# A change to a kernel

A Trainium2 kernel in raw Bass. Each change is traced through the code before it is run; then its result is given, and at the end why.

## The inputs

From the reference program:

~~~python
D_MODEL = 1024
BATCH = 1
SEQ = 256
DEPTH = 1
CHUNK = 64
Q_BLOCK = 128
TOKEN_BLOCK = 128
EPS = 1e-6
SB_HEADS = 8
SB_HEAD_DIM = 64
SB_WIDTH = SB_HEADS * SB_HEAD_DIM
MLA_HEADS = 8
MLA_NOPE_DIM = 64
MLA_ROPE_DIM = 32
MLA_QK_DIM = MLA_NOPE_DIM + MLA_ROPE_DIM
MLA_V_DIM = 64
MLA_Q_RANK = 384
MLA_KV_RANK = 256
MLA_WIDTH = MLA_HEADS * MLA_V_DIM
ROPE_THETA = 10000.0
MIX_WIDTH = SB_WIDTH + MLA_WIDTH
IN_SPLITS = (SB_WIDTH, 2 * SB_WIDTH, 3 * SB_WIDTH,
             3 * SB_WIDTH + MLA_Q_RANK,
             3 * SB_WIDTH + MLA_Q_RANK + MLA_KV_RANK)
IN_PROJ_WIDTH = 3 * SB_WIDTH + MLA_Q_RANK + MLA_KV_RANK + MLA_ROPE_DIM
PEER_HEADS = 8
PEER_N_KEYS = 128
PEER_N_EXPERTS = PEER_N_KEYS * PEER_N_KEYS
PEER_KEY_DIM = 256
PEER_HALF_DIM = PEER_KEY_DIM // 2
PEER_TOPK = 16
DEPTH_2 = 2
GRID_W = 64
CTX_LEN = 256
FOURIER_WIDTH = D_MODEL // 4
FOURIER_GROUPS = 4
FOURIER_GROUP_DIM = FOURIER_WIDTH // FOURIER_GROUPS
DIFF_WIDTH = D_MODEL - FOURIER_WIDTH
def setup_inputs(seed=0):
    out = dict(first_inputs(seed))
    for name, value in second_inputs(seed + 1).items():
        if name != "x":
            out[name + "_2"] = value
    return out
def setup_inputs(seed=0):
    import zlib
    import numpy as np
    out = dict(_drawn_inputs(seed))
    spreads = {}
    factors = {'cq_norm': 5.559,
     'ckv_norm': 3.715,
     'q_norm': 4.879,
     'k_norm': 4.94,
     'sb_out_norm': 4.996,
     'mla_out_norm': 5.003,
     'ffn_norm': 8.0,
     'peer_w_q': 4.932,
     'peer_sub_keys': 4.917,
     'peer_u': 5.431,
     'peer_v': 4.919,
     'mix_norm_g_2': 2.792,
     'ev_lambda_q2_2': 8.0,
     'ev_lambda_k2_2': 8.0,
     'ev_subln_g_2': 25.98,
     'od_pw1_b_2': 43.292,
     'od_dw_b_2': 34.499,
     'od_ln_g_2': 91.336,
     'od_ln_b_2': 200.0,
     'od_pw2_b_2': 156.907,
     'ada_b_2': 3.474,
     'ffn_norm_g_2': 8.0,
     'ev_lambda_q1_2': 6.025,
     'ev_lambda_k1_2': 3.77}
    for name, (base, spread) in spreads.items():
        noise = np.random.default_rng([zlib.crc32(name.encode()), seed]).standard_normal(out[name].shape)
        drawn = base * np.exp(spread * noise) if base else spread * noise
        out[name] = __import__('jax').numpy.asarray(drawn.astype(out[name].dtype))
    for name, factor in factors.items():
        out[name] = (out[name] * factor).astype(out[name].dtype)
    return out
~~~

## The kernel

This version passes the check below. Parts that the changes do not touch are left out, as marked.

~~~python
from contextlib import ExitStack
import numpy as np
import concourse.bass as bass
from concourse import mybir
ALU = mybir.AluOpType
ACT = mybir.ActivationFunctionType
F32 = mybir.dt.float32
F32R = mybir.dt.float32r
I32 = mybir.dt.int32
U32 = mybir.dt.uint32
AX = mybir.AxisListType
P = 128
T = 256
# ... lines 14 to 21 left out
NKEY, TOPK, PH = 128, 16, 8
J = 128
UT = J // 2
# ... lines 25 to 28 left out
CONV = 31
PADL = CONV // 2
PE_CONV = (3, 4, 5, 6, 7)
TAPG = -(-CONV // 4)
# ... lines 33 to 37 left out
NB = 4
LAMBDA_INIT = 0.2
FF_PEEL, FF_UNROLL, FF_LOOPS = 3, 4, 4
GB = 4
ROUND = 12582912.0
ADA_U = 32
IN_ORDER = (6, 7, 8, 0, 1, 2, 3, 4, 5)
def plan_tiles():
# ... lines 46 to 48 left out
    t += [("u", c) for c in range(J)]
    t += [("v", c) for c in range(J)]
# ... lines 51 to 53 left out
    for layer in range(2):
# ... lines 55 to 83 left out
def plan_groups():
# ... lines 85 to 105 left out
    g += [("uw", c) for c in range(UT, J)]
    g += [("g", c) for c in range(T // GB)]
# ... lines 108 to 124 left out
TILES = plan_tiles()
GROUPS = plan_groups()
TILE_NO = {name: n for n, name in enumerate(TILES)}
GROUP_NO = {name: n for n, name in enumerate(GROUPS)}
assert len(TILE_NO) == len(TILES) and len(GROUP_NO) == len(GROUPS)
IN_BANK = (5, 6, 9)
BY_LOGS = 6
NORM_CHUNKS = (8, 3, 2, 4, 4, 8, 8, 8, 8, 8, 8, 8, 8)
def squares_before(k):
    return sum((n + 1) // 2 for n in NORM_CHUNKS[:k])
BY_POOL = ("in", "pq", "u", "ek", "ev", "eq", "ef", "pw1", "a", "b")
# ... lines 136 to 143 stand in the diff
    return sum(by_pool(t) for t in TILES[:n])
def dve_no(n):
    return split_no(n) - pool_no(n)
def at(it, per, value, n):
    v = value(n)
    return v if it is None else it * (value(n + per) - v) + v
LAST_TILE = {("u", c): TILE_NO["u", 2 * c + 1] for c in range(UT // 2)}
LAST_TILE |= {("uw", c): TILE_NO["u", c] for c in range(UT, J)}
# ... lines 152 to 156 left out
LAST_TILE |= {("vs", q): TILE_NO["v", J - 1] for q in range(4)}
# ... lines 158 to 165 left out
PARAMS = [("attn_norm", 8), ("cq_norm", 3), ("ckv_norm", 2), ("sb_out_norm", 4), ("mla_out_norm", 4),
          ("ffn_norm", 8), ("ada_b", 96), ("mix_norm_g", 16), ("ffn_norm_g", 16), ("subln", 1),
          ("pw1_b", 16), ("dw_w", PE_CONV[0] * CONV), ("dw_p", len(PE_CONV) * TAPG * 4), ("dw_b", 8), ("ln_g", 8), ("ln_b", 8), ("pw2_b", 8),
          ("final_g", 8), ("cc", 16), ("lambdas", 4), ("q_norm", 96), ("k_norm", 96), ("fw", 128)]
CONSTS = [("ident", 128), ("iota", 128), ("ntri", 128), ("nones", 128),
          ("mask", ATT), ("invf", 16), ("eye32", 32)]
CONSTS2 = [("cos", T), ("sin", T), ("dc", 128), ("ds", 128), ("ct", 2 * T), ("nst", 2 * T)]
# ... lines 173 to 178 left out
def build(nc, d):
    with ExitStack() as ctx:
# ... lines 181 to 184 left out
        ring = sb("ring", [P, NS, SLOT])
        arena_at = -(-nc.sbuf_base // 32) * 32
        arena = sb("arena", [P, J * T])
# ... lines 188 to 195 left out
        fgh, fgl = (nc.alloc_sbuf_tensor_at(name, [P, 2, T], F32R, offset=arena_at + 4 * (J * T - n * 2 * T))
# ... lines 197 to 207 left out
        rT = sb("rT", [P, 4, T])
# ... lines 209 to 215 left out
        acc_all = ctx.enter_context(nc.psum_tensor("acc_all", [P, 2048], F32))
        acc = [acc_all[:, 512 * i:512 * (i + 1)] for i in range(4)]
# ... lines 218 to 222 left out
        ident, iota = con("ident"), con("iota")
        ntri, nones, mask = con("ntri"), con("nones"), con("mask")
        def cut(spec, base=0):
# ... lines 226 to 229 left out
            assert at <= J * T, at
# ... lines 231 to 256 left out
        a2 = cut([("qT", 4096), ("sc", 4096), ("cand", 2048), ("oh", 2048)], base=J * T // 2)
# ... lines 258 to 261 left out
        a2r = cut([("s", 256), ("iu", 256), ("i", 256), ("b", 128), ("bu", 128), ("ab", 256), ("au", 256),
                   ("out", TB * 384)], base=J * T // 2 + 12288)
# ... lines 264 to 269 left out
        oneA = sq[:, 0:2 * GB * P].rearrange("p (b g n) -> p b g n", b=2, g=GB)
        oneB = sq[:, 1024:1024 + 2 * GB * P].rearrange("p (b g n) -> p b g n", b=2, g=GB)
# ... lines 272 to 312 left out
        low_by_pool, low_by_dve = sem("low_by_pool"), sem("low_by_dve")
        tile_used = sem("tile_used")
# ... lines 315 to 357 left out
        rows_by_dve, rows_by_act, rows_by_pool = sem("rows_by_dve"), sem("rows_by_act"), sem("rows_by_pool")
        distances = sem("distances")
        ada_used = sem("ada_used")
# ... lines 361 to 386 left out
        def used(eng, n, it=None, per=0):
            eng.wait_ge(tile_used, at(it, per, split_no, n + 1))
        def split_high(n, it=None, per=0):
# ... lines 390 to 395 left out
        def split_low(eng, n, it=None, per=0):
            q = split_no(n)
            eng.wait_ge(high_ready, at(it, per, split_no, n) + 1)
            if q >= 2:
                eng.wait_ge(tile_used, at(it, per, split_no, n) - 1)
            mine = low_by_pool if by_pool(TILES[n]) else low_by_dve
            eng.tensor_tensor(wl[:, q % 2, :], ring[:, n % NS, :], wh[:, q % 2, :], ALU.subtract)\
                .then_inc(mine, 1)
        def low_ready(eng, n, it=None, per=0):
            if by_pool(TILES[n]):
# ... lines 406 to 408 left out
        def is_split(n):
            return n < len(TILES) and TILES[n][0] in BY_POOL + BY_DVE
# ... lines 411 to 425 left out
        def up_no(layer, f, it=None):
# ... lines 427 to 433 left out
            def do(self, ins):
                ins.then_inc(self.s, 1)
                self.n += 1
                self.eng.wait_ge(self.s, self.n)
        def over_ff(eng, step):
            for f in range(FF_PEEL):
                step(f)
            with eng.Fori(0, FF_LOOPS) as it:
                for i in range(FF_UNROLL):
                    step(FF_PEEL + i, it)
            for f in range(FF_PEEL + FF_UNROLL * FF_LOOPS, NF):
# ... lines 445 to 448 left out
        def _(sp):
# ... lines 450 to 453 left out
            def released(n, it=None, per=0):
                kind, c = TILES[n][0:2]
                if is_split(n):
                    low_ready(sp, n, it, per)
                elif kind == "sk":
                    full(sp, ("ss", 1, 2 * c + 1))
                elif kind == "wo" and c < 4:
                    sp.wait_ge(wo_first, c + 1)
                elif kind == "wo":
                    full(sp, ("wo", c - 4))
                else:
                    full(sp, (kind, c // 2))
            def load(n, it=None, per=0):
                name = TILES[n]
# ... lines 468 to 486 left out
            def load_ada(m, it=None):
                if m >= 2:
                    sp.wait_ge(ada_used, m - 1 if it is None else it * 2 + (m - 1))
# ... lines 490 to 497 left out
            while n < len(TILES):
                kind = TILES[n][0]
# ... lines 500 to 504 left out
                if kind == "u" and TILES[n][1] == NS:
# ... lines 506 to 510 left out
                elif kind == "u" and TILES[n][1] == UT:
# ... lines 512 to 515 left out
                elif kind == "v" and TILES[n][1] == NS:
                    full(sp, ("g", T // GB - 1))
                    load_ada(ADA_U)
                    load_ada(ADA_U + 1)
                    count = J // NS - 1
                    with sp.Fori(0, count) as it:
                        load_both(n, ADA_U + 2, it)
                    n += NS * count
                elif kind == "a" and TILES[n][2] == FF_PEEL:
                    with sp.Fori(0, FF_LOOPS) as it:
                        for i in range(3 * FF_UNROLL):
                            load(n + i, it, 3 * FF_UNROLL)
                    n += 3 * FF_UNROLL * FF_LOOPS
                else:
                    load(n)
                    n += 1
            for q in range(4):
# ... lines 533 to 536 left out
        def _(pe):
# ... lines 538 to 585 left out
            def features(ps, kind, c, src, chunks=(0, 1), ready=None):
                for m in chunks:
                    w = w8(tile(kind, 2 * c + m))
# ... lines 589 to 619 left out
            def split_features(kind, c, groups, turn=None, chunks=(0, 1)):
                banks = [(bank(name), parts) for name, parts in groups]
                for m in chunks:
                    split_product(TILE_NO[kind, 2 * c + m],
# ... lines 624 to 626 left out
            def split_tokens(tiles, width, blocks):
                at_k, starts = 0, range(0)
                for n in tiles:
                    per = SLOT // width
                    if n == tiles[0]:
                        first = {}
                        for q, (out, bank_no, parts, tb) in enumerate(blocks):
                            first.setdefault(bank_no, q * per)
                        starts = first.values()
# ... lines 636 to 653 left out
            def spread(bank_no, last=None):
                for k in range(4):
                    last = mm(acc[bank_no][:, k * P:(k + 1) * P],
                              csil[:, 4 * (bank_no % 2) + k, bank_no // 2:bank_no // 2 + 1].broadcast_to([P, P]), ident,
                              start=True, stop=True)
                return last
            def keep_busy(n):
                for _ in range(n):
                    mm(acc[3][:, 0:P], ones, ones, start=True, stop=True)
# ... lines 663 to 721 left out
            for i, new, one, two_, three, four in attention_rounds():
# ... lines 723 to 756 left out
                if four is not None:
# ... lines 758 to 760 left out
                    outputs(acc[3], lambda tb: vt[:, tb, four, :], two["PT"][:, four % 2, :], four).then_inc(mo_done, 1)
# ... lines 762 to 830 left out
            for c in range(T // GB):
                ps = bank(("g", c))
                pe.wait_ge(rows_by_dve, c + 1)
# ... lines 834 to 878 left out
            k0 = bank(("k", 0))
# ... lines 880 to 1053 left out
        def _(act):
            st = Steps(act, act_step)
            A = nc.scalar.activation
            def norm(k, src, n, waits, prev=None, piece_ready=None, gain=None, shift=None, first=None, first_at=0, second_at=2):
# ... lines 1058 to 1062 left out
                if shift is not None:
                    A(raw_h[:, :, T:T + 1], shift.unsqueeze(2), ACT.Copy).then_inc(shift_high, 1)
# ... lines 1065 to 1155 left out
            for c in IN_ORDER:
# ... lines 1157 to 1164 left out
                elif c < 4:
                    ins = A(sbk[:, 2 * c - 4:2 * c - 2, :], ps[:, :], ACT.Copy)
                elif c < 6:
                    ins = A(sbv[:, c - 4, :], ps[:, :], ACT.Copy)
                elif c == 6:
                    ins = A(cq[:, 0:2, :], ps[:, :], ACT.Copy)
                elif c == 7:
# ... lines 1172 to 1185 left out
                elif c == 8:
# ... lines 1187 to 1190 left out
                elif c == 0:
                    rootof(2)
                    latent_ready("uq")
                elif c == 1:
                    latent_ready("ukv")
            nc.scalar.preload_act_table_set("natural_log_exp_and_others")
            for i, new, one, two_, three, four in attention_rounds():
# ... lines 1198 to 1229 left out
                if three is not None and three % 2:
                    act.wait_ge(o_done, three + 1)
                    A(sbT[:, three // 2, :], acc[1][:, 0:T], ACT.Copy).then_inc(o_moved, 1)
# ... lines 1233 to 1235 left out
                if four is not None and four % 2:
                    act.wait_ge(mo_done, four + 1)
                    A(mlaT[:, four // 2, :], acc[3][:, 0:T], ACT.Copy).then_inc(mo_moved, 1)
# ... lines 1239 to 1242 left out
            norm(5, x[:, :, :], KC, [], prev=("norm", 4), piece_ready=lambda q: drained(act, ("wo", q)),
                 gain=par("ffn_norm"), first=TILE_NO["pq", 0], first_at=3, second_at=3)
# ... lines 1245 to 1264 left out
            def activate(it):
                for i in range(NB):
# ... lines 1267 to 1270 left out
                    used(act, n + 1, it, 2 * NB)
                    A(arena[:, bass.ds(it * (NB * 512) + i * 512, 512)], psr[b][:, :], ACT.Gelu).then_inc(bank_drained[b], 1)
            def gelu_pair(c, it=None):
                for n in (c, c + 1):
                    b, ub = use(GROUP_NO["uw", n], NB)
# ... lines 1276 to 1282 stand in the diff
                    if it is not None or is_split(n + 2):
                        split_high(n + 2, it, NB)
                    used(act, n, it, NB)
# ... lines 1286 to 1291 stand in the diff
                    activate(it)
                act.wait_ge(router_max, tb + 1)
                A(r_b[:, :, :], r_b[:, :, :], ACT.Exp).then_inc(router_exp, 1)
            for n in range(2):
                ps = full(act, ("rt", n))
                A(rT[:, 3, n * P:(n + 1) * P], ps[:, 2 * P:3 * P], ACT.Copy, scale=-1.0)
                drains(A(rT[:, 0:3, n * P:(n + 1) * P], ps[:, 0:3 * P].rearrange("p (q t) -> p q t", q=3), ACT.Copy),
                       ("rt", n))
            nc.scalar.preload_act_table_set("gelu_and_others")
# ... lines 1301 to 1308 stand in the diff
                    full(act, ("g", g_no - 2))
                mine = (0, GB - 1) if g_no % 2 else (GB - 1,)
                for g in mine:
                    ins = A(oneA[:, g_no % 2, g, :], iota, ACT.Abs, scale=-1.0, bias=rT[:, 0, t + g:t + g + 1])
                ins.then_inc(distances, 1)
                act.wait_ge(distances, g_no + 1)
                for g in mine:
                    row = oneA[:, g_no % 2, g, :]
                    ins = A(row, row, ACT.Relu, scale=rT[:, 3, t + g:t + g + 1], bias=rT[:, 2, t + g:t + g + 1])
# ... lines 1318 to 1325 stand in the diff
                a = j * T if it is None else it * (KC * T) + j * T
                part = arena[:, a:a + T] if it is None else arena[:, bass.ds(a, T)]
                A(hh[:, j % KC, :], part, ACT.Copy).then_inc(c_high, 1)
            for i in range(NB):
                drained(act, ("g", T // GB - 1 - i))
# ... lines 1331 to 1336 left out
            with act.Fori(0, J // KC - 1) as it:
                for j in range(KC):
                    step(j, it)
            for j in range(J - KC, J - 2):
                step(j)
            used(act, TILE_NO["v", J - 1])
# ... lines 1343 to 1346 left out
            norm(6, x[:, :, :], KC, [], prev=None, piece_ready=lambda q: drained(act, ("vt", q)),
                 gain=gsc[:, 1, :], shift=mod(0, 0), first=TILE_NO["eq", 0])
# ... lines 1349 to 1393 left out
            for s in range(4):
                A(vall[:, s, 0:512], acc[s][:, :], ACT.Copy).then_inc(values_in, 1)
            for what, i in diff_order():
# ... lines 1397 to 1406 left out
                elif what == "aT":
# ... lines 1408 to 1410 left out
                    A(aT[i // 2 % 2][:, :, (i % 2) * P:(i % 2 + 1) * P],
                      acc[i % 2][:, :].rearrange("p (s t) -> p s t", s=4), ACT.Copy).then_inc(aT_moved, 1)
                elif what == "o2":
                    act.wait_ge(o2_made, i + 1)
                    A(osq[:, i, :], acc[2][:, 0:T], ACT.Square)
                    A(oT[:, i, :], acc[2][:, 0:T], ACT.Copy).then_inc(o2_moved, 1)
            act.wait_ge(o_summed, H2)
            inverse_root(small[:, 20:32], small[:, 8:20], acc[3][:, 0:4 * H2:2], VD).then_inc(o_root, 1)
# ... lines 1419 to 1464 left out
            norm(8, x[:, :, :], KC, [(("rt2", 2), None)], prev=("norm", 7), piece_ready=lambda q: drained(act, ("eo", q)),
                 gain=gsc[:, 2, :], shift=mod(0, 3), first=TILE_NO["a", 0, 0], first_at=3, second_at=3)
# ... lines 1467 to 1469 left out
            norm(9, x[:, :, :], KC, [], prev=("norm", 8), piece_ready=added(0, 2),
                 gain=gsc[:, 3, :], shift=mod(1, 0), first=TILE_NO["pw1", 0])
# ... lines 1472 to 1494 left out
            def replicas(c):
# ... lines 1496 to 1498 left out
                for b in range(4):
                    act.wait_ge(rep_made, 4 * n + b + 1)
                    A(rep[:, n % 2, b, :], acc[b][:, 0:REPW], ACT.Copy).then_inc(rep_moved, 1)
            for what, c in conv_order():
                if what == "pw1":
                    gate_of(c)
                elif what == "rep":
                    replicas(c)
                elif what == "conv":
# ... lines 1508 to 1516 left out
            norm(11, x[:, :, :], KC, [], prev=("norm", 10), piece_ready=added(X_ADDS["ffn0"]),
                 gain=gsc[:, 4, :], shift=mod(1, 3), first=TILE_NO["a", 1, 0], first_at=3, second_at=3)
# ... lines 1519 to 1524 left out
        def _(dve):
            V = nc.vector
            st = Steps(dve, dve_step)
            TT, TS, STT = V.tensor_tensor, V.tensor_scalar, V.scalar_tensor_tensor
            def norm(k, n=D, out=None):
# ... lines 1530 to 1533 left out
                if k in IN_BANK:
                    TS(ms[:, :], ps[:, 0:T], 1.0 / n, EPS, ALU.mult, ALU.add).then_inc(mean_made, 1)
                    dve.wait_ge(root, k + 1)
                    V.reciprocal(rinv[:, :], rms[:, :]).then_inc(inverted, 1)
                    dve.wait_ge(inverted, IN_BANK.index(k) + 1)
                    return
                drains(TS(ms[:, :], ps[:, 0:T], 1.0 / n, EPS, ALU.mult, ALU.add), ("norm", k))
# ... lines 1541 to 1604 left out
            def modulate(src, dst, gain, shift, signal):
                n0 = st.n
                for c in range(0, KC, 2):
                    TT(dst[:, c:c + 2, :], src[:, c:c + 2, :], rinv[:, :].unsqueeze(1).broadcast_to([P, 2, T]), ALU.mult)\
                        .then_inc(dve_step, 1)
                    st.n += 1
                for c in range(KC):
                    dve.wait_ge(dve_step, n0 + c // 2 + 1)
                    ins = TS(dst[:, c, :], dst[:, c, :], gain[:, c:c + 1], shift[:, c:c + 1], ALU.mult, ALU.add)
# ... lines 1614 to 1617 left out
            V.memset(eps, EPS).then_inc(ones_made, 1)
            V.memset(ones, 1.0).then_inc(ones_made, 1)
            norm(0, out=acc[1][:, 0:T])
# ... lines 1621 to 1623 left out
            normalise(0, par("attn_norm"), inverse=acc[1][:, 0:T])
# ... lines 1625 to 1629 left out
            st.do(TS(small[:, 5:6], small[:, 4:5], LAMBDA_INIT, None, ALU.add))
            lam_s = small[:, 5:6]
            st.do(TS(small[:, 6:7], par("subln"), 1.0 - LAMBDA_INIT, None, ALU.mult))
            subln = small[:, 6:7]
            pos, ang, turns, args = small[:, 56:58], rope_t[:, 0, 0:32], rope_t[:, 1, 0:32], rope_t[:, 3, 0:32]
            st.do(V.tensor_copy(pos, pos_i[:, :]))
            st.do(TT(ang.rearrange("p (b n) -> p b n", b=TB), con("invf").unsqueeze(1).broadcast_to([P, TB, 16]),
                     pos.unsqueeze(2).broadcast_to([P, TB, 16]), ALU.mult))
            st.do(TS(turns, ang, 1.0 / (2 * np.pi), ROUND, ALU.mult, ALU.add))
            st.do(TS(turns, turns, ROUND, None, ALU.subtract))
# ... lines 1640 to 1644 left out
            st.do(TS(args, ang, 3.1415925, -3.1415925, ALU.min, ALU.max))
            st.do(TS(rope_t[:, 3, 32:64], args, -1.0, None, ALU.mult))
            st.do(TT(rope_t[:, 3, 32:64], rope_t[:, 3, 32:64], args, ALU.max))
            TS(rope_t[:, 3, 32:64], rope_t[:, 3, 32:64], -1.0, float(np.pi / 2), ALU.mult, ALU.add)\
# ... lines 1649 to 1656 left out
            for n, (src, gname) in enumerate(((qt, "q_norm"), (kt, "k_norm"))):
# ... lines 1658 to 1661 left out
                if n:
                    for tb in range(TB):
                        st.do(V.tensor_copy(kt[:, tb, :, NOPE:QKD],
                                            kpe[:, tb, :].unsqueeze(1).broadcast_to([P, H1, ROPE])))
# ... lines 1666 to 1668 left out
                st.do(V.tensor_reduce(hm, tsq[:, :, :], AX.X, ALU.add))
                TS(hm, hm, 1.0 / QKD, EPS, ALU.mult, ALU.add).then_inc(head_ms, 1)
                dve.wait_ge(head_root, n + 1)
                st.do(V.reciprocal(hr, hr))
                st.do(TT(flat, flat, hr.unsqueeze(2).broadcast_to([P, 16, QKD]), ALU.mult))
                st.do(TT(flat, flat, par(gname).unsqueeze(1).broadcast_to([P, 16, QKD]), ALU.mult))
                x1, x2 = src[:, :, :, NOPE:NOPE + 16], src[:, :, :, NOPE + 16:QKD]
                sn, cs = (sc_[:, q, :, :].unsqueeze(2).broadcast_to([P, TB, H1, 16]) for q in range(2))
# ... lines 1677 to 1682 left out
            for i, new, one, two_, three, four in attention_rounds():
                if two_ is not None:
# ... lines 1685 to 1690 left out
                    st.do(V.reciprocal(stat[:, b, 6:8], stat[:, b, 4:6]))
                    e = two["E"][:, b, :]
                    TS(e[:, 0:P], e[:, 0:P], sm(b, 6), None, ALU.mult)
                    TS(e[:, P:ATT], e[:, P:ATT], sm(b, 7), None, ALU.mult).then_inc(probs, 1)
# ... lines 1695 to 1707 left out
                if one is not None:
                    b = one % 2
                    ps = full(dve, ("s", one))
                    st.do(V.memset(ps[0:64, 0:ATT].rearrange("p (a c) -> p a c", a=6)[:, 1:6:4, :], -1e30))
                    V.reduce_max(sm(b, 0), ps[:, 0:P], AX.X)
                    st.do(V.reduce_max(sm(b, 1), ps[:, P:ATT], AX.X))
                    TS(stat[:, b, 2:4], stat[:, b, 0:2], -QKD ** -0.5, None, ALU.mult).then_inc(neg_max, 1)
# ... lines 1715 to 1731 left out
            for c in range(2):
                ps = full(dve, ("pq", c))
                drains(TT(qT[:, 2 * c:2 * c + 2, :], ps[:, :].rearrange("p (c t) -> p c t", c=2),
                          rinv[:, :].unsqueeze(1).broadcast_to([P, 2, T]), ALU.mult), ("pq", c))
            def top16(vals, idx, rows):
                for m, r in enumerate(rows):
                    ins = V.max(vals[:, m, 0:8], r)
                st.do(ins)
                for m, r in enumerate(rows):
                    V.max_index(idx[:, m, 0:8], vals[:, m, 0:8], r)
                for m, r in enumerate(rows):
                    ins = V.match_replace(out=r, in_to_replace=vals[:, m, 0:8], in_values=r, imm_value=-3.0e38)
                st.do(ins)
                for m, r in enumerate(rows):
                    ins = V.max(vals[:, m, 8:16], r)
                st.do(ins)
                for m, r in enumerate(rows):
                    ins = V.max_index(idx[:, m, 8:16], vals[:, m, 8:16], r)
                st.do(ins)
            s_h = r_s[:, :, :].rearrange("p (h c) k -> p h c k", c=2)
            i_at = acc[1][:, 256:512]
            i_h = i_at.rearrange("p (h c k) -> p h c k", h=PH, c=2)
            steps = acc[1][:, 0:TOPK]
            st.do(V.tensor_copy(steps, iota[:, 0:TOPK]))
            for tb in range(TB):
# ... lines 1757 to 1759 left out
                st.do(V.tensor_copy(i_at, a2r["iu"].bitcast(U32)))
                first = acc[1][:, 128:256].rearrange("p (h k) -> p h k", h=PH)
                st.do(V.tensor_copy(first, s_h[:, :, 0, :]))
                st.do(TT(cand.rearrange("p h (a b) -> p h a b", a=TOPK),
                         first.unsqueeze(3).broadcast_to([P, PH, TOPK, TOPK]),
                         s_h[:, :, 1, :].unsqueeze(2).broadcast_to([P, PH, TOPK, TOPK]), ALU.add))
                top16(r_b, r_bu, [cand[:, m, :] for m in range(PH)])
                st.do(V.tensor_copy(small[:, 40:48], r_b[:, :, 0]))
                TT(r_b[:, :, :], r_b[:, :, :], small[:, 40:48].unsqueeze(2).broadcast_to([P, PH, TOPK]),
                   ALU.subtract).then_inc(router_max, 1)
                flat = a2r["bu"].bitcast(U32)
                TS(r_au[:, 0, :], flat, 4, None, ALU.logical_shift_right)
                st.do(TS(r_au[:, 1, :], flat, 15, None, ALU.bitwise_and))
                st.do(V.tensor_copy(r_ab[:, :, :], r_au[:, :, :]))
                for c in range(2):
                    st.do(TT(oh, steps.unsqueeze(1).broadcast_to([P, PH * TOPK, TOPK]),
                             r_ab[:, c, :].unsqueeze(2).broadcast_to([P, PH * TOPK, TOPK]), ALU.is_equal))
                    o4 = a2["oh"].rearrange("p (h k a) -> p h k a", h=PH, k=TOPK)
                    st.do(TT(o4, o4, i_h[:, :, c, :].unsqueeze(2).broadcast_to([P, PH, TOPK, TOPK]), ALU.mult))
                    st.do(V.tensor_reduce(r_out[:, tb, c, :], oh, AX.X, ALU.add))
                dve.wait_ge(router_exp, tb + 1)
                st.do(V.tensor_reduce(small[:, 48:56], r_b[:, :, :], AX.X, ALU.add))
                st.do(V.reciprocal(small[:, 48:56], small[:, 48:56]))
                TT(r_out[:, tb, 2, :].rearrange("p (h k) -> p h k", h=PH), r_b[:, :, :],
                   small[:, 48:56].unsqueeze(2).broadcast_to([P, PH, TOPK]), ALU.mult).then_inc(routed, 1)
            def modulation(m):
# ... lines 1786 to 1790 left out
                STT(out=w, in0=w, scalar=1.0, in1=c_rows[0], op0=ALU.mult, op1=ALU.mult,
                    accum_out=ada[:, m, 0:1]).then_inc(ada_used, 1)
            def biases():
                dve.wait_ge(ada_used, NADA)
# ... lines 1795 to 1799 left out
                mg, fgn = par("mix_norm_g"), par("ffn_norm_g")
                for n, (layer, part, col, g) in enumerate(((0, 1, 1, mg), (0, 1, 0, mg), (0, 4, 0, fgn),
                                                           (1, 1, 0, mg), (1, 4, 0, fgn))):
                    st.do(STT(out=gsc[:, n, :], in0=mod(layer, part, col), scalar=1.0,
                              in1=g[:, 8 * layer:8 * layer + 8], op0=ALU.add, op1=ALU.mult))
            other = arena[:, J * T - D:J * T]
# ... lines 1806 to 1834 stand in the diff
                for i in range(NB):
                    onto(it, i)
                    rows_of(it * (NB * GB) + (i + 2) * GB, i % 2)
            for i in range(NB):
                onto(n_it - 1, i)
                if i < 2:
                    rows_of(T - 2 * GB + i * GB, i)
            t0 = TILE_NO["v", 0]
            def c_lows(j, it=None):
                a = j * T if it is None else it * (KC * T) + j * T
                part = arena[:, a:a + T] if it is None else arena[:, bass.ds(a, T)]
                dve.wait_ge(c_high, j + 1 if it is None else it * KC + (j + 1))
                TT(hl[:, j % KC, :], part, hh[:, j % KC, :], ALU.subtract).then_inc(c_low, 1)
            def step(j, it=None):
                used(dve, t0 + j, it, KC)
                c_lows(j + 2, it)
                split_low(nc.vector, t0 + j + 2, it, KC)
            for j in range(2):
                c_lows(j)
                split_low(nc.vector, t0 + j)
            for j in range(J - 2):
                step(j)
                if j % 2 == 0:
                    modulation(ADA_U + j // 2)
# ... lines 1859 to 1861 left out
            used(dve, TILE_NO["v", J - 1])
            for half in range(2):
                drains(V.tensor_copy(vtok[:, 2 + half, :], full(dve, ("vs", 2 + half))[:, :]), ("vs", 2 + half))
# ... lines 1865 to 1878 left out
            for m in range(4):
                used(dve, TILE_NO["eq", m])
                raw_shift(small[:, 8 + m:9 + m], acc[m])
                st.do(TT(qf[:, m, :], acc[m][:, 0:T], rinv[:, :], ALU.mult))
                st.do(TS(qf[:, m, :], qf[:, m, :], small[:, 8 + m:9 + m], None, ALU.add))
# ... lines 1884 to 1887 left out
            for n in range(2):
# ... lines 1889 to 1892 left out
                for r in range(0, P, 64):
                    V.tensor_copy(rot[r:r + 32, :, :], src[r + 32:r + 64, :, :])
                    ins = V.tensor_copy(rot[r + 32:r + 64, :, :], src[r:r + 32, :, :])
# ... lines 1896 to 1899 left out
                TT(rot[:, :, :], rot[:, :, :], c2["sin"].unsqueeze(1).broadcast_to([P, H2, T]), ALU.mult)
                st.do(TT(src, src, c2["cos"].unsqueeze(1).broadcast_to([P, H2, T]), ALU.mult))
# ... lines 1902 to 1904 left out
            for i in range(2 * H2 + 1):
                if i < 2 * H2:
                    b = i % 2
                    for c in range(2):
                        ps = full(dve, ("s2", i, c))
                        ins = V.reduce_max(sm(b, c), ps[:, :], AX.X)
                    st.do(ins)
                    TS(stat[:, b, 2:4], stat[:, b, 0:2], -SBD ** -0.5, None, ALU.mult).then_inc(neg_max2, 1)
                if i >= 1:
# ... lines 1914 to 1917 left out
                    st.do(V.reciprocal(stat[:, b, 6:8], stat[:, b, 4:6]))
                    st.do(TT(sm(b, 7), sm(b, 7), lam_s, ALU.mult))
                    e0, e1 = E01[0][n % 3], E01[1][n % 3]
                    st.do(TS(e1, e1, sm(b, 7), None, ALU.mult))
# ... lines 1922 to 1924 left out
            for p_ in range(3):
                part = slice(4 * p_, 4 * p_ + 4)
                TT(roots[:, part, :], ident.unsqueeze(1).broadcast_to([P, 4, P]),
                   small[:, 20 + 4 * p_:24 + 4 * p_].unsqueeze(2).broadcast_to([P, 4, P]), ALU.mult).then_inc(o_spread, 1)
# ... lines 1929 to 1947 left out
            def ffn(layer):
# ... lines 1949 to 1954 left out
                def step(f, it=None):
                    ga, gb = GROUP_NO["fa", layer, f], GROUP_NO["fb", layer, f]
                    ba, bb = ga % NB, gb % NB
                    if f > 1:
                        dve.wait_ge(a_right, up_no(layer, f, it))
                        TT(fs[:, f % 2, :], psr[ba][:, 0:T], rights[0], ALU.add).then_inc(bank_drained[ba], 1)
                        split_low(nc.vector, TILE_NO["d", layer, f - 1], it, per)
                    q = NF * layer + f + 1
                    if f < 2 and it is None:
# ... lines 1964 to 1967 left out
                        def gate():
# ... lines 1969 to 1975 left out
                        rescale_a(f)
                        if f == 0:
                            raw_low_parts(TILE_NO["a", layer, 1])
                            rescale_b()
                            def second():
# ... lines 1981 to 1987 stand in the diff
                            gated_low()
                        return
                    dve.wait_ge(b_right, up_no(layer, f, it))
                    TT(psr[bb][:, T:2 * T], psr[bb][:, 0:T], rights[1], ALU.add).then_inc(b_summed, 1)
                    dve.wait_ge(b_summed, up_no(layer, f, it))
# ... lines 1993 to 1996 left out
                    if it is None and f == NF - 1:
                        split_low(nc.vector, TILE_NO["d", layer, NF - 1])
# ... lines 1999 to 2003 left out
                for f in range(KC):
# ... lines 2005 to 2008 left out
                    STT(out=x[:, f, :], in0=acc[f // 2][:, (f % 2) * T:(f % 2 + 1) * T],
# ... lines 2010 to 2025 left out
            def gate(c):
                if c < 2:
                    used(dve, TILE_NO["pw1", 2 * c + 1])
                    for m in range(2):
                        n = 2 * m + c
                        raw_shift(small[:, 8 + n:9 + n], acc[2 * c + m], pb[:, 2 * c + m:2 * c + m + 1])
                    TT(csig[:, c, :], acc[2 * c + 1][:, 0:T], rinv[:, :], ALU.mult).then_inc(rescaled, 1)
                    up = upad[:, c, PADL:PADL + T]
                    st.do(TT(up, acc[2 * c][:, 0:T], rinv[:, :], ALU.mult))
# ... lines 2035 to 2043 left out
            def convolve(k0, k1):
                n = len(chunks)
                with dve.Fori(k0, k1) as k:
                    for i, c in enumerate(chunks):
                        dve.wait_ge(dve_step, k * n + (st.n + i - k0 * n - n + 1))
                        STT(out=cv[:, c, :], in0=upad[:, c, bass.ds(k, T)], scalar=dw[:, bass.ds(k + c * CONV, 1)],
                            in1=cv[:, c, :], op0=ALU.mult, op1=ALU.add).then_inc(dve_step, 1)
                st.n += (k1 - k0) * n
            for c in chunks:
                gate(c)
            for c in chunks:
                if c < 2:
                    dve.wait_ge(gated_raw, c + 1)
                else:
                    drained(dve, ("pw1", c))
# ... lines 2059 to 2067 stand in the diff
            nc.vector.nop().then_inc(conv_sum, 1)
            ps = full(dve, ("mean", 0))
            for c in range(0, KC, 2):
                STT(out=xc[:, c:c + 2, :], in0=ps[:, 0:T].unsqueeze(1).broadcast_to([P, 2, T]), scalar=-1.0 / D,
                    in1=cv[:, c:c + 2, :], op0=ALU.mult, op1=ALU.add).then_inc(centred, 1)
# ... lines 2073 to 2079 left out
            for c in range(4):
                ps = full(dve, ("pw2", c))
                for m in range(2):
                    f = 2 * c + m
                    ins = TS(cv2[:, f, :], ps[:, m * T:(m + 1) * T], par("pw2_b")[:, f:f + 1],
# ... lines 2085 to 2102 left out
        def _(pool):
            def lows(n, count):
                with pool.Fori(0, count // 4) as it:
                    for i in range(4):
                        split_low(nc.gpsimd, n + i, it, 4)
                for i in range(count - count % 4, count):
                    split_low(nc.gpsimd, n + i)
            split_low(nc.gpsimd, 0)
            pool.wait_ge(h_low, 4)
            split_low(nc.gpsimd, 1)
            lows(2, 16)
            lows(TILE_NO["pq", 4], 12)
            lows(TILE_NO["u", 0], J)
            drained(pool, ("rt", 0))
            drained(pool, ("rt", 1))
            pool.wait_ge(ada_used, ADA_U)
            for c in range(T // GB):
                if c >= 2:
                    full(pool, ("g", c - 2))
                for g in (1, 2):
                    t = c * GB + g
                    ins = nc.gpsimd.tensor_scalar(oneA[:, c % 2, g, :], iota, rT[:, 0, t:t + 1], rT[:, 2, t:t + 1],
                                                  ALU.is_equal, ALU.mult)
# ... lines 2126 to 2135 left out
            def diagonal(n):
                for _ in range(min(n, len(pieces))):
                    i, k = pieces.pop(0)
                    nc.gpsimd.tensor_tensor(
                        diag[:, i, k * TAPG // 2:(k + 1) * TAPG // 2, :].rearrange("p k (b n) -> p (k b) n", n=32),
                        con("eye32").unsqueeze(1).broadcast_to([P, half, 32]),
                        dw[:, i, k * half:(k + 1) * half].unsqueeze(2).broadcast_to([P, half, 32]),
                        ALU.mult).then_inc(diagonals, 1)
# ... lines 2144 to 2149 stand in the diff
                    if layer == 0 and it is None:
                        if f == 2:
                            nc.gpsimd.memset(a4["up"], 0.0).then_inc(padded, 1)
                        diagonal(1 if f == 2 else 3)
                over_ff(pool, step)
# ... lines 2155 to 2158 left out
def constants():
# ... lines 2160 to 2162 left out
    c = {"ident": np.eye(P), "iota": np.broadcast_to(p, (P, P)),
# ... lines 2164 to 2167 left out
    c["invf"] = np.broadcast_to(inv.astype(f), (P, 16))
# ... lines 2169 to 2175 left out
    c["ds"] = np.kron(np.eye(2), np.sin(a) / 8)
# ... lines 2177 to 2192 left out
def kernel(**inputs):
# ... lines 2194 to 2205 left out
    for n, k in enumerate(("q1", "k1", "q2", "k2")):
# ... lines 2207 to 2209 left out
    dw[:CONV] = a["od_dw_w_2"][0].reshape(CONV, KC, P)
    params = {
# ... lines 2212 to 2217 left out
        "dw_w": dw[:CONV, 0:PE_CONV[0]].transpose(2, 1, 0).reshape(P, -1),
# ... lines 2219 to 2222 left out
        "lambdas": lam, "q_norm": np.broadcast_to(a["q_norm"], (P, QKD)),
        "k_norm": np.broadcast_to(a["k_norm"], (P, QKD)), "fw": fw,
    }
    c1, c2 = constants()
    arrays = {
# ... lines 2228 to 2237 left out
        "peer_u": np.ascontiguousarray(
            a["peer_u"][0].reshape(P, J, KC, P).transpose(1, 3, 2, 0)).reshape(J, P, -1),
        "peer_v": np.ascontiguousarray(a["peer_v"][0].reshape(P, J, D).transpose(1, 0, 2)),
# ... lines 2241 to 2249 left out
    d = {n: nc.dram_tensor(f"in_{n}", v.shape, mybir.dt.from_np(v.dtype), kind="ExternalInput").ap()
         for n, v in arrays.items()}
    d["out"] = nc.dram_tensor("out_0", (P, KC, T), F32, kind="ExternalOutput").ap()
# ... lines 2253 to 2255 left out
~~~

## The check

Each version is built for the chip and then run in the instruction-level simulator with its race detector on. The run must end, and the outputs must be finite and agree with the reference within bounds. A version can fail by a data race, a semaphore race, a deadlock, NaN or inf, wrong values, a read of memory that it has not written, or a refusal by the build. The simulator fills memory that was never written with NaN and refuses most reads of bytes that still belong to an earlier tile.

## Change 1, to the kernel above

~~~diff
--- before.py
+++ after.py
@@ -136,8 +136,9 @@
 BY_DVE = ("v", "d")
 RAW_TILES = [(kind, c) for kind in ("pq", "eq", "pw1") for c in range(4)]
 RAW_TILES += [(kind, layer, f) for layer in range(2) for f in range(2) for kind in ("a", "b")]
+FIRST_DOWN = [("d", layer, 0) for layer in range(2)]
 def by_pool(t):
-    return t[0] in BY_POOL and t not in RAW_TILES
+    return t[0] in BY_POOL and t not in RAW_TILES or t in FIRST_DOWN
 def split_no(n):
     return sum(t[0] in BY_POOL + BY_DVE for t in TILES[:n])
 def pool_no(n):
@@ -1276,7 +1277,7 @@
                     act.wait_ge(bank_drained[b], ub + 1 if it is None else it + (ub + 1))
                 part = arena[:, c * T:(c + 2) * T] if it is None else arena[:, bass.ds(it * (NB * T) + c * T, 2 * T)]
                 A(part, part, ACT.Gelu).then_inc(activated, 1)
-            def activate_wide(first, it=None):
+            def activate_wide(first, it=None, rows=None):
                 for i in range(NB):
                     c = first + i
                     n = TILE_NO["u", c]
@@ -1286,6 +1287,8 @@
                     A(rights[i], psr[GROUP_NO["uw", c] % NB][:, T:2 * T], ACT.Copy).then_inc(right_moved, 1)
                     if i % 2 == 0 and c > UT:
                         gelu_pair(c - 2, it)
+                    if rows is not None and i == 2:
+                        rows()
             turns = UT // NB
             for tb, (lo, hi) in enumerate(((0, 3), (3, turns // 2))):
                 with act.Fori(lo, hi) as it:
@@ -1301,8 +1304,6 @@
             activate_wide(UT)
             with act.Fori(0, UT // NB - 2) as it:
                 activate_wide(UT + NB, it)
-            activate_wide(J - NB)
-            gelu_pair(J - 2)
             def weigh(g_no):
                 t = g_no * GB
                 if g_no >= 2:
@@ -1318,8 +1319,12 @@
                 ins.then_inc(rows_by_act, 1)
             drained(act, ("rt", 0))
             drained(act, ("rt", 1))
-            act.wait_ge(ada_used, ADA_U)
-            for c in range(T // GB):
+            def first_rows():
+                act.wait_ge(ada_used, ADA_U)
+                weigh(0)
+            activate_wide(J - NB, rows=first_rows)
+            gelu_pair(J - 2)
+            for c in range(1, T // GB):
                 weigh(c)
             t0 = TILE_NO["v", 0]
             def c_highs(j, it=None):
@@ -1806,29 +1811,30 @@
             dve.wait_ge(c_spread, 1)
             drained(dve, ("rt", 0))
             drained(dve, ("rt", 1))
+            keys = acc[2][:, 0:P]
+            def rows_of(t, b):
+                if b == 0:
+                    TS(oneA[:, b, 0, :], keys, rT[:, 0, bass.ds(t, 1)], rT[:, 2, bass.ds(t, 1)], ALU.is_equal, ALU.mult)
+                TT(oneB[:, b, :, :], keys.unsqueeze(1).broadcast_to([P, GB, P]),
+                   rT[:, 1, bass.ds(t, GB)].unsqueeze(2).broadcast_to([P, GB, P]), ALU.is_equal).then_inc(rows_by_dve, 1)
             modulation(0)
             for c in range(UT, J):
+                if c == J - 1:
+                    st.do(V.tensor_copy(keys, iota))
+                    rows_of(0, 0)
+                    rows_of(GB, 1)
                 dve.wait_ge(right_moved, c - UT + 1)
                 drains(TT(arena[:, c * T:(c + 1) * T], psr[GROUP_NO["uw", c] % NB][:, 0:T], rights[c % NB], ALU.add),
                        ("uw", c))
                 if c % 2 == 0 and c < J - 2:
                     modulation((c - UT) // 2 + 1)
             act_out = arena[:, :].rearrange("p (j t) -> p j t", t=T)
-            keys = acc[2][:, 0:P]
-            st.do(V.tensor_copy(keys, iota))
-            def rows_of(t, b):
-                if b == 0:
-                    TS(oneA[:, b, 0, :], keys, rT[:, 0, bass.ds(t, 1)], rT[:, 2, bass.ds(t, 1)], ALU.is_equal, ALU.mult)
-                TT(oneB[:, b, :, :], keys.unsqueeze(1).broadcast_to([P, GB, P]),
-                   rT[:, 1, bass.ds(t, GB)].unsqueeze(2).broadcast_to([P, GB, P]), ALU.is_equal).then_inc(rows_by_dve, 1)
             def onto(it, i):
                 b = (GROUP_NO["g", 0] + i) % NB
                 dve.wait_ge(bank_full[b], it + bank_fills(("g", i)))
                 part = act_out[:, :, bass.ds(it * (NB * GB) + i * GB, GB)]
                 TT(part, psr[b][:, :].rearrange("p (g n) -> p n g", g=GB), part, ALU.mult)\
                     .then_inc(bank_drained[b], 1)
-            rows_of(0, 0)
-            rows_of(GB, 1)
             n_it = T // GB // NB
             dve.wait_ge(activated, UT // 2)
             with dve.Fori(0, n_it - 1) as it:
@@ -1981,7 +1987,7 @@
                                 gated_low()
                                 raw_low_parts(TILE_NO["b", layer, 1])
                             normalise((3, 5)[layer], gsc[:, (2, 4)[layer], :], mod(layer, 3),
-                                      {0: gate, 1: second, 2: lambda: split_low(nc.vector, TILE_NO["d", layer, 0])})
+                                      {0: gate, 1: second})
                         else:
                             rescale_b()
                             gate()
@@ -2059,9 +2065,10 @@
                 TS(cv[:, c, :], upad[:, c, 0:T], dw[:, c * CONV:c * CONV + 1], par("dw_b")[:, c:c + 1],
                    ALU.mult, ALU.add).then_inc(dve_step, 1)
             st.n += len(chunks)
-            taps = (1, 4, 5, 8, 12, 16, CONV)
+            taps = (1, 1, 3, 5, 8, 12, CONV)
             for i, (k0, k1) in enumerate(zip(taps, taps[1:])):
-                convolve(k0, k1)
+                if k1 > k0:
+                    convolve(k0, k1)
                 if i < len(PE_CONV):
                     gate(PE_CONV[i])
             dve.wait_ge(dve_step, st.n)
@@ -2144,6 +2151,8 @@
             def ffn(layer):
                 def step(f, it=None):
                     if f < 2 and it is None:
+                        if f:
+                            split_low(nc.gpsimd, TILE_NO["d", layer, 0])
                         return
                     for what in ("a", "b"):
                         split_low(nc.gpsimd, TILE_NO[what, layer, f], it, 3 * FF_UNROLL)
~~~

### Trace

1. Hunks in order.
 - `by_pool` also accepts `("d", layer, 0)`. This alters `pool_no`, `dve_no`, `split_low`'s choice of `low_by_pool` or `low_by_dve`, and `low_ready`.
 - `activate_wide` gains `rows`, called at i == 2.
 - ACT's last `activate_wide(J - NB)` moves after the `rt` waits, with `weigh(0)` inside it (oneA row 3, `distances`, `rows_by_act`).
 - DVE writes `keys` (acc[2]) and `rows_of(0,0)`, `rows_of(GB,1)` at c = 127 (`rows_by_dve`).
 - DVE drops its low part of d0.
 - `taps` changes, and empty ranges are skipped.
 - Pool makes d0's low part at f == 1.

2. ACT rows. `weigh(0)` waits `ada_used >= 32`. DVE runs `modulation(0)`, then one for each even c from 64 to 124: 1 + 31 = 32. The last follows the drain of uw 124, which needs `right_moved` 61; ACT has passed that in trip i = 0. Could the new wait hang? `gelu_pair(J - 4)`, immediately before `rows()`, already waits for the drain of uw 125, which DVE issues after `modulation(31)`. So nothing new is waited for.

3. Operands of `weigh(0)`. It reads `rT`, which ACT itself filled, and `drained(act, ("rt", 0))` and `("rt", 1)` now precede it. Abs and Relu run with a Gelu set active; the Trainium skill's ScalarE activation page says cheap functions such as relu and abs are in every set. `distances` still reaches 1 for g_no 0, and the loop continues from 1, so 64 groups are counted once each.

4. DVE rows at c = 127. `modulation(31)` came at c = 124, earlier on the same queue, so the 32 modulations are issued before `keys` is written into acc[2]. `st.do` waits for the copy before `rows_of` reads `keys`. `rows_by_dve` gets 1 and 2 for groups 0 and 1, as PE's `c + 1` expects. `dve.wait_ge(activated, UT // 2)` still stands before `onto`. The hidden placement of `rights` is not visible; sq appears to hold the ada slots, given the `ada_used` wait. No fault is shown here.

5. Convolution. Ranges become (1,1) skipped, (1,3), (3,5), (5,8), (8,12), (12,31): taps 1 to 30 once each. The wait inside uses `st.n` minus `k0 * n`, so for k = k0 it asks for `st.n + i - n + 1`, the same chunk's previous tap or an op no earlier than it. Gates still run for all five PE_CONV entries. Closed.

6. d0 on Pool, directly. Which order do tiles have? DVE makes lows in the order a1, b1 (in `second`), then d0, counted by one semaphore; step f makes d(f-1). The matching layer order is a0 b0 a1 b1 d0 a2 b2 d1 a3 b3 d2 ..., numbered 0 upward; a_f is 3f-1 for f >= 2. Pool makes d0 at f = 1, ahead of a2, b2. `split_low` waits for `high_ready` and `tile_used`, so wl is free. SBUF operands on Pool are legal. The straight-line use closes.

7. d0 in a loop. SP's loader calls `released(n, it, per)`, which calls `low_ready(sp, n, it, per)` for a split tile, and that branches once on `by_pool(TILES[n])` while `it` varies. Does a looped load release d0? The ring has NS slots (`ring[:, n % NS, :]`). NS follows from the v phase: 64 modulations remain after ADA_U, two are loaded first, and each of `J // NS - 1` trips loads two (`it * 2`); 31 trips give 62, so NS = 4. The loop starts at `("a", layer, 3)`, index 8. It reuses the slot of index 4, which is d0. The body of `load` is left out, but `released` is its slot guard and takes `it` and `per`.

8. Before the change, index 4 and its images 16, 28, 40 (d0, d4, d8, d12) were all DVE tiles, so the one branch served all trips. Now d0 is Pool's while d4, d8, d12 remain DVE's. The value is `at(it, 12, pool_no, n)`, that is `it * (pool_no(16) - pool_no(4)) + pool_no(4)`, and `low_ready` needs one more than it, as a low of tile n brings. Pool tiles among 4..15 are d0, a2, b2, a3, b3, a4, b4, a5, b5: 9. A steady period holds only 8.

9. With base = pool_no(4), `low_by_pool` reaches base+1 at index 4 and base+9 at 15. Then 17:10, 18:11, 20:12, 21:13, 23:14, 24:15, 26:16, 27:17, 29:18, 30:19, 32:20, 33:21, 35:22, 36:23, 38:24, 39:25, 41:26, 42:27, 44:28.
 - it = 0, loading 8: needs base+1, right.
 - it = 1, loading 20 over d4: needs base+10, low of index 17. That is the wrong producer, but it can be met.
 - it = 2, loading 32 over d8: needs base+19, low of index 30. Met, since 30 is already loaded.
 - it = 3, loading 44 over d12: needs base+28, which Pool reaches only with index 44 itself.

10. FF_LOOPS is 4, so it = 3 is run. SP holds the load of index 44 (a15) until Pool has made the low part of index 44. Pool's `split_low` for 44 waits for its `high_ready`, and that high part comes from the tile SP has not loaded. Could another Pool tile supply the count? Pool's order is a, b by step and index 43 (d13) is DVE's, so none can. The cycle holds on every schedule, in layer 0.

11. A possible earlier race at it = 1. Pool's low of 17 waits `tile_used` only through index 15, so it does not by itself prove that DVE has finished reading d4's slot (index 16). Whether ACT's high part of 17 follows a later DVE increment, which would order it, stands in left-out lines. In time, d4's low is needed straight after b5, so it is probably finished. This is possible rather than certain.

12. Weighing: the row moves and taps close. The reclassified d0 breaks the linear extrapolation of the released tile's count, giving an excess of 0, 1, 2 and 3. The circular wait at it = 3 is certain on the printed counts; the race at it = 1 depends on unseen ACT waits. The forecast is a hang in the first feed-forward loop, with a reported race on the ring slot as the alternative.

Verdict before the run: it deadlocks (chance of passing: 6 in 100).

### Result

The version failed with a data race.

~~~text
RaceCondition: Single-core race (core 0)
WRITE(ring) without proper synchronization with prior op READ(ring) which is DVE instruction #1311, but this WRITE is only synchronized with DVE instructions through #1310. The current op is SDMA packets on HWDGE queue of SP (qSPDynamicHW) engines 0,1,2,3,4,5,6,7,8,9,10,11,12,13,14,15 (#457 on engine 0).
Prior Instruction I-11485 : DVE TensorTensor wait:S[tile_used]>=R[DVE_tmp_11482] out=[dt.float32r@wl_set:[[2048, 128], [1, 1024]]] in=[dt.float32@ring_set:[[4096, 128], [1, 1024]], dt.float32r@wh_set:[[2048, 128], [1, 1024]]] op=AluOpType.subtract  update:S[low_by_dve]++1
Current Instruction I-457 :  SP DMACopy out=[dt.float32@ring_set:[[4096, 128], [1, 1024]], R64[SP_bcreg0_lo:SP_bcreg0_hi]] in=[dt.float32@in_ffn_a_set:R[SP_tmp_455][[1024, 128], [1, 1024]], R64[SP_bcreg0_lo:SP_bcreg0_hi]] queue=qSPDynamicHW mode=Copy oob_is_err=True cce_op=AluOpType.bypass single_packet=False ant_dge_precooked=True  update:S[tile_ready0]+=16
~~~

## Trying a fix

Steps 7 to 9 and 11 found it: `released` applies Pool's branch to `("d", layer, 0)` and its DVE images. Instruction I-457 loads `in_ffn_a`; it waits for Pool's low, so DVE read #1311 of `ring` stays uncovered beyond #1310. Both producers' counts are needed.

~~~diff
--- before.py
+++ after.py
@@ -455,5 +455,9 @@
             def released(n, it=None, per=0):
                 kind, c = TILES[n][0:2]
-                if is_split(n):
+                if it is not None and TILES[n] in FIRST_DOWN:
+                    low_ready(sp, n)
+                    gain = dve_no(n + 2 * per) - dve_no(n + per)
+                    sp.wait_ge(low_by_dve, it * gain + (dve_no(n + per) - gain + 1))
+                elif is_split(n):
                     low_ready(sp, n, it, per)
                 elif kind == "sk":
~~~

Trip 0 waits for Pool's low of d0; its DVE count, `dve_no(n)`, is already due by then. Trips 1 to 3 wait for exactly d4, d8 and d12, since each period holds four DVE tiles. The excess Pool counts vanish, and with them the deadlock. The risk is the left-out call of `released`, which likely passes the old slot owner, and a second fault in the moved rows or taps hidden behind the first. Chance of passing: 77 in 100.

The patched version passed the check.

The run confirms that the ring race is gone and that neither feared second fault showed; the patched version was not run on a chip. The patch cures the fault. In trips 1 to 3 its wait for d0's low is already met, so it adds no real order, and no part of the change is given up. That `released` receives the old slot owner rested on left-out lines. The moved rows and `taps` were tested together with it.

## Why change 1 failed

The deciding rule comes from the code: `low_ready` picks its semaphore once per loop body, by `if by_pool(TILES[n]):`, while `it` varies only the count. The lines under that branch are left out; that each waits on its own producer's semaphore is read from `mine` in `split_low` and from the message. One such wait can therefore stand for a tile and its images in later trips only if all of them have one producer and its count grows by the same amount each trip, or if other waits order what it counts behind each image's low. Before the change DVE made all four low parts, so one linear count on `low_by_dve` protected the slot. On a chip, too, the load could overwrite d4 before DVE has read it: the Trainium skill's architecture page calls unsynchronised access to the same memory a real hazard.

The trace in hindsight. Steps 7 to 9 reached the cause, including "That is the wrong producer, but it can be met." Step 11 then held the race only possible, because ACT's waits are left out and d4's low "is probably finished", and step 12 ranked it below the hang. Two things misled the verdict: likely timing was weighed against a missing order, and the certain hang at trip 3 was put ahead of a race at trip 1.

The printed `eng.wait_ge(tile_used, at(it, per, split_no, n) - 1)` shows that Pool's low of 17 does not cover index 16. An order through ACT's left-out waits was still conceivable; the run shows that none protects the load. The message names no trip, but the counts point to trip 1: in trip 2 the load waits for the low of index 30, and by the same line that low waits for the use of index 28, which is d8.

The count for trip 3, base+28 at index 44, recounts correctly, so that hang remains a second consequence, which no run reached. The patched version does not have it: in every trip it asks Pool only for d0's low, and it takes the count for d4, d8 and d12 from `low_by_dve`.

To carry over. When a peeled tile changes its producer engine, check every loop that uses it as the first-trip template for a slot's release: unless its later images signal the same semaphore, with the same gain in count each trip, or other waits order the release behind their lows, the loop or its wait needs a change, such as treating the first trip apart, as the patch does. Where a wait is met by the wrong producer, rank the resulting race by its trip, ahead of a hang in a later trip.
